# A change to a kernel

A Trainium2 kernel in raw Bass. Each change is traced through the code before it is run; then its result is given, and at the end why.

## The inputs

From the reference program:

~~~python
D_MODEL = 1024
BATCH = 1
SEQ = 512
DEPTH = 2
DEC_BATCH = 8
DEC_SEQ = 1
PAST_LEN = 4096
PAGE_SIZE = 128
N_META = 16
N_MIXERS = 2
N_RET_LAYERS = (DEPTH + 1) // 2
N_CONV_LAYERS = DEPTH // 2
RET_HEADS = 4
RET_DK = D_MODEL // RET_HEADS
RET_DV = 2 * RET_DK
RET_VDIM = RET_HEADS * RET_DV
RET_IN = 2 * D_MODEL + 2 * RET_VDIM
RET_CHUNK = 128
ROPE_BASE = 10000.0
CONV_DIM = D_MODEL
CONV_WIDTH = 3
D_FF = 2816
FFN_CONV_WIDTH = 3
NORM_EPS = 1e-6
GN_EPS = 1e-6
kernel_name = "retnet_shortconv_convffn_decoder_step"
_drawn_inputs = setup_inputs
def setup_inputs(seed: int = 0) -> dict:
    key = jax.random.key(seed)
    ks = jax.random.split(key, 20)
    nrm = jax.random.normal
    f32 = jnp.float32
    return {
        "x_prompt": nrm(ks[0], (BATCH, SEQ, D_MODEL), f32),
        "x_sample": nrm(ks[1], (DEC_BATCH, DEC_SEQ, D_MODEL), f32),
        "state_ret": 0.05 * nrm(ks[2], (N_RET_LAYERS, DEC_BATCH, RET_HEADS, RET_DK, RET_DV), f32),
        "state_conv": nrm(ks[3], (N_CONV_LAYERS, DEC_BATCH, CONV_WIDTH - 1, CONV_DIM), f32),
        "state_ffn": nrm(ks[4], (DEPTH, DEC_BATCH, FFN_CONV_WIDTH - 1, D_FF), f32),
        "meta_tokens": nrm(ks[5], (N_META, D_MODEL), f32),
        "norm_mix": 1.0 + 0.05 * nrm(ks[6], (DEPTH, D_MODEL), f32),
        "norm_ffn": 1.0 + 0.05 * nrm(ks[7], (DEPTH, D_MODEL), f32),
        "norm_final": 1.0 + 0.05 * nrm(ks[8], (D_MODEL,), f32),
        "w_ret_in": nrm(ks[9], (N_RET_LAYERS, D_MODEL, RET_IN), f32) * D_MODEL ** -0.5,
        "w_ret_out": nrm(ks[10], (N_RET_LAYERS, RET_VDIM, D_MODEL), f32) * RET_VDIM ** -0.5,
        "w_sc_in": nrm(ks[11], (N_CONV_LAYERS, D_MODEL, 3 * CONV_DIM), f32) * D_MODEL ** -0.5,
        "w_sc_conv": nrm(ks[12], (N_CONV_LAYERS, CONV_WIDTH, CONV_DIM), f32) * CONV_WIDTH ** -0.5,
        "w_sc_out": nrm(ks[13], (N_CONV_LAYERS, CONV_DIM, D_MODEL), f32) * CONV_DIM ** -0.5,
        "w_ffn_in": nrm(ks[14], (DEPTH, D_MODEL, 2 * D_FF), f32) * D_MODEL ** -0.5,
        "w_ffn_conv": nrm(ks[15], (DEPTH, FFN_CONV_WIDTH, D_FF), f32) * FFN_CONV_WIDTH ** -0.5,
        "b_ffn_conv": 0.02 * nrm(ks[16], (DEPTH, D_FF), f32),
        "w_ffn_out": nrm(ks[17], (DEPTH, D_FF, D_MODEL), f32) * D_FF ** -0.5,
    }
def setup_inputs(seed=0):
    import zlib
    import numpy as np
    out = dict(_drawn_inputs(seed))
    spreads = {}
    factors = {'b_ffn_conv': 3.849}
    for name, (base, spread) in spreads.items():
        noise = np.random.default_rng([zlib.crc32(name.encode()), seed]).standard_normal(out[name].shape)
        drawn = base * np.exp(spread * noise) if base else spread * noise
        out[name] = __import__('jax').numpy.asarray(drawn.astype(out[name].dtype))
    for name, factor in factors.items():
        out[name] = (out[name] * factor).astype(out[name].dtype)
    return out
~~~

## The kernel

This version passes the check below. Parts that the changes do not touch are left out, as marked.

~~~python
from contextlib import ExitStack
import numpy as np
import concourse.bass as bass
from concourse import mybir
F32 = mybir.dt.float32
F32R = mybir.dt.float32r
ACT = mybir.ActivationFunctionType
ALU = mybir.AluOpType
P = 128
D = 1024
KD = D // P
N_META, SEQ, NB = 16, 512, 8
TP = N_META + SEQ
T = TP + NB
HEADS, DK, DV = 4, 256, 512
VDIM = HEADS * DV
DFF = 2816
JF = DFF // P
PAST = 4096
EPS = 1e-6
BLK = [(128 * j, min(128, TP - 128 * j)) for j in range(5)]
PCOL = [0, 528, 928, 1200, 1344]
PTOT = 1360
C_RET = 8
N_RET = T - C_RET
N_SC = T - 12
UNIT = 1024
NR, NS = 2, 4
U_HEAD = 16
U_FFN_IN = [HEADS * U_HEAD, HEADS * U_HEAD + 44 + 22 + 24 + 8]
U_FFN_OUT = [u + 44 for u in U_FFN_IN]
U_SC_IN = U_FFN_OUT[0] + 22
U_SC_OUT = U_SC_IN + 24
U_ALL = U_FFN_OUT[1] + 22
X_SETUP = 6
PAIR_A, PAIR_B = (1, 2), (0, 3)
PAIRS = (PAIR_A, PAIR_B)
DOWN = PAIR_A + PAIR_B
XW_RET = X_SETUP + 8 * HEADS
XW_FFN = [XW_RET + 8, XW_RET + 24]
XW_SC = XW_RET + 16
SEED = 3
FF_STATE, FF_CONV, FF_BIAS, FF_ROWS = 0, 32, 38, 40
D_MIX, D_FFN, D_FINAL, D_CONV, D_STATE, D_ROWS = 0, 2, 4, 5, 8, 24
def build(nc, io):
    ctx = ExitStack()
    def sem(name):
        return ctx.enter_context(nc.semaphore(name))
    def sb(name, shape, dt=F32, scope=ctx):
        return scope.enter_context(nc.sbuf_tensor(name, shape, dt))
    with ctx:
        X = sb("x_res", [P, KD, T])
        with ExitStack() as s0:
            YT = sb("y_t", [P, KD, 520], scope=s0)
        HH = sb("h_hi", [P, KD * T + P], F32R)
        HL = sb("h_lo", [P, KD * T + P], F32R)
        RAW = sb("w_raw", [P, NR, UNIT])
        WH = sb("w_hi", [P, NS, UNIT], F32R)
        WL = sb("w_lo", [P, NS, UNIT], F32R)
        TMP = sb("tmp", [P, 5, T])
        R = sb("rms", [P, T])
        RN = sb("rms_rows", [P, 5])
        CF = sb("ffn_consts", [P, JF, FF_ROWS])
        CD = sb("model_consts", [P, KD, D_ROWS])
        GF = [sb(f"ffn_last{l}", [P, 10, JF]) for l in range(2)]
        GC = sb("conv_last", [P, 10, KD])
        IDENT = sb("ident", [P, P])
        MEAN_D = sb("mean_d", [P, P])
        MEAN_V = sb("mean_v", [P, P])
        EPST = sb("eps", [P, 1])
        SEEDT = sb("seed", [P, 8])
        PS = ctx.enter_context(nc.psum_tensor("ps", [P, 8, 512], F32))
        VSCR = nc.dram_tensor("v_scratch", (NB, DV), F32, kind="Internal").ap()
        with ExitStack() as s1:
            XN = sb("x_rows", [P, 5, D], scope=s1)
            RF = sb("ffn_rows", [FF_ROWS, DFF], scope=s1)
            RD = sb("model_rows", [D_ROWS, D], scope=s1)
        with ExitStack() as s2:
            with ExitStack() as s3:
                VB = sb("v_bcast", [P, NB, DV], scope=s3)
            ZRH = sb("ret_z_hi", [P, 4, N_RET], F32R, scope=s2)
            ZRL = sb("ret_z_lo", [P, 4, N_RET], F32R, scope=s2)
            S = sb("state_ring", [P, 4, 2 * DV], scope=s2)
            KV = sb("kv_out", [P, 2, DV], scope=s2)
            Q = sb("q_rot", [P, 2, T], scope=s2)
            K = sb("k_rot", [P, 2, T], scope=s2)
            V = sb("v_rows", [P, 5, DV], scope=s2)
            KN = sb("k_rows", [P, 5, DK], scope=s2)
            G = sb("gate", [P, 4 * N_RET], scope=s2)
            PR = sb("scores", [P, PTOT], scope=s2)
            O = sb("ret_out", [P, 4, T], scope=s2)
            OS = sb("dec_out_rows", [NB, DV], scope=s2)
            QM = sb("q_masked", [P, 2, NB * NB], scope=s2)
            DEC = sb("decay", [P, TP + 6], scope=s2)
            COS = sb("cos_r", [P, T], scope=s2)
            SIN = sb("sin_r", [P, T], scope=s2)
        with ExitStack() as s4:
            ZH = sb("z_hi", [P, JF, N_SC], F32R, scope=s4)
            ZL = sb("z_lo", [P, JF, N_SC], F32R, scope=s4)
        with ExitStack() as s5:
            YN = sb("y_rows", [P, 5, D], scope=s5)
            STF = [sb(f"ffn_state_rows{l}", [5 * JF, 2, P], scope=s5) for l in range(2)]
            STC = sb("conv_state_rows", [10 * KD, P], scope=s5)
        x_in, rows_in, tab_in = sem("x_in"), sem("rows_in"), sem("tab_in")
# ... lines 105 to 111 left out
        const_ready = sem("const_ready")
        unit_done = sem("unit_done")
        setup_t = sem("setup_t")
        stat_done, rows_stat = sem("stat_done"), sem("rows_stat")
# ... lines 116 to 121 left out
        h_hi, h_sq, rstd, rows_rstd = sem("h_hi_ready"), sem("h_sq"), sem("rstd"), sem("rows_rstd")
        v_ready, kn_ready, kv_ready = sem("v_ready"), sem("kn_ready"), sem("kv_ready")
# ... lines 124 to 127 left out
        lo_ready = sem("lo_ready")
        x_written, tables_ready, cr_ready = sem("x_written"), sem("tables_ready"), sem("cos_r_ready")
        h_lo, ss_sum, r_ready, rn_ready = sem("h_lo_ready"), sem("ss_sum"), sem("r_ready"), sem("rn_ready")
# ... lines 131 to 137 left out
        def halves(ap, a=2):
            return ap.rearrange("p (a n) -> p a n", a=a)
        def slot(s, w):
            return PS[:, 2 * s:2 * s + 2, 0:w]
        def h_cols(t, k, c, n):
            return t[:, k * T + c:k * T + c + n]
# ... lines 144 to 146 left out
        def _(pool):
# ... lines 148 to 158 left out
            pool.memset(SEEDT[:, 2:3], 0.0).then_inc(lo_ready, NR)
            pool.memset(SEEDT[:, 3:4], 0.0).then_inc(up_read, SEED)
            pool.memset(SEEDT[:, 4:5], 0.0).then_inc(sc_read, SEED)
            pool.wait_ge(setup_t, 8)
            pool.memset(QM[:], 0.0).then_inc(const_ready, 1)
        N_CONST = 7
        @block.sync
        def _(sp):
            for b in range(4):
                sp.dma_start(XN[:, b, :], io["x_prompt"][0, P * b:P * (b + 1), :]).then_inc(x_in, 16)
            sp.dma_start(XN[0:16, 4, :], io["meta_tokens"]).then_inc(x_in, 16)
            sp.dma_start(XN[16:24, 4, :], io["x_sample"][:, 0, :]).then_inc(x_in, 16)
            sp.dma_start(RD[D_MIX:D_MIX + 2, :], io["norm_mix"]).then_inc(rows_in, 16)
            sp.dma_start(RD[D_FFN:D_FFN + 2, :], io["norm_ffn"]).then_inc(rows_in, 16)
            sp.dma_start(RD[D_FINAL:D_FINAL + 1, :], io["norm_final"].rearrange("(a d) -> a d", a=1)).then_inc(rows_in, 16)
            sp.dma_start(RD[D_CONV:D_CONV + 3, :], io["w_sc_conv"][0]).then_inc(rows_in, 16)
            sp.dma_start(RD[D_STATE:D_STATE + 16, :], io["state_conv"][0].rearrange("b r d -> (b r) d")).then_inc(rows_in, 16)
            sp.dma_start(RF[0:16, :], io["state_ffn"][0].rearrange("b r d -> (b r) d")).then_inc(rows_in, 16)
            sp.dma_start(RF[16:32, :], io["state_ffn"][1].rearrange("b r d -> (b r) d")).then_inc(rows_in, 16)
            sp.dma_start(RF[FF_CONV:FF_CONV + 6, :], io["w_ffn_conv"].rearrange("l r d -> (l r) d")).then_inc(rows_in, 16)
            sp.dma_start(RF[FF_BIAS:FF_BIAS + 2, :], io["b_ffn_conv"]).then_inc(rows_in, 16)
# ... lines 180 to 188 left out
            def in_heads(h, n):
                c, m = n, U_HEAD
                half = slice((n % 2) * 512, (n % 2) * 512 + 512)
                if n < 4:
                    load(w_in0[0, half, :], h * DK + (n // 2) * D, 256, 4, n, U_HEAD, h)
                elif n < 8:
                    load(w_in0[0, (n - 4) * 256:(n - 3) * 256, :], h * DV + 2 * D, DV, 2, n, U_HEAD, h)
                elif n < 12:
                    load(w_in0[0, half, :], h * DV + (2 * D + VDIM + ((n - 8) // 2) * 256), 256, 4, n, U_HEAD, h)
                else:
                    load(w_out0[0, bass.ds(h * DV, DV), :], (n - 12) * 256, 256, 4, n, U_HEAD, h)
# ... lines 200 to 202 left out
            sp.wait_ge(setup_t, 8)
            sp.dma_start(COS[:], io["cos"]).then_inc(tab_in, 16)
            sp.dma_start(SIN[:], io["sin"]).then_inc(tab_in, 16)
            with sp.Fori(0, HEADS) as h:
                for n in range(6):
                    in_heads(h, n)
                sp.dma_start(DEC[:], io["decay"][bass.ds(h, 1)].rearrange("o p n -> (o p) n")).then_inc(dec_in, 16)
# ... lines 210 to 213 left out
                sp.wait_ge(v_ready, 5 * h + 5)
# ... lines 215 to 235 left out
            def ffn_units(l):
# ... lines 237 to 275 left out
        def _(pe):
            mm = pe.matmul
            def three(s, w, lhs, xh, xl, first, last):
                wh, wl = lhs
                for n, (a, b) in enumerate(((wh, xh), (wh, xl), (wl, xh))):
                    for half in range(2):
                        out = mm(PS[:, 2 * s + half, 0:w], a, b[:, half * w:(half + 1) * w],
                                 start=first and n == 0, stop=last and n == 2)
                return out
            def unit_ready(c, m=0, i=0):
                pe.wait_ge(lo_ready, m * i + (NR + c + 1))
            def lhs_pair(c, kk, e, step=1):
                lo = kk * 256 + (e * P if step == 1 else e)
                hi = lo + P if step == 1 else (kk + 1) * 256
                return WH[:, c % NS, lo:hi:step], WL[:, c % NS, lo:hi:step]
            def pair_of_k(c0, slots, n0, c, w, step=1, m=0, i=0, h_ready=None, between=None):
                for half in range(2):
                    unit_ready(c + half, m, i)
                    for kk in range(4):
                        k = 4 * half + kk
                        if h_ready is not None:
                            pe.wait_ge(h_lo, h_ready + k + 1)
                        for e in range(2):
                            out = three(slots[e], w, lhs_pair(c + half, kk, e, step),
                                        h_cols(HH, k, c0, 2 * w), h_cols(HL, k, c0, 2 * w), k == 0, k == KD - 1)
                    out.then_inc(unit_done, 1)
                    if half == 0 and between is not None:
                        between()
            def statistic(s, ones, src, w):
                for half in range(2):
                    out = mm(PS[:, 2 * s + half, 0:w], ones[:], src[:, half * w:(half + 1) * w], start=True, stop=True)
                return out
            def norm_statistic(norm, x_all, n):
                pe.wait_ge(ss_sum, 7 * (norm + 1))
                pe.wait_ge(x_written, x_all)
                statistic(3, MEAN_D, TMP[:, 2, 0:n], n // 2).then_inc(stat_done, 1)
            pe.wait_ge(const_ready, N_CONST)
            pe.wait_ge(x_in, 16 * 6)
            for b in range(4):
                for k in range(KD):
                    out = pe.transpose(PS[:, 2 * b + k // 4, (k % 4) * P:(k % 4 + 1) * P], XN[:, b, k * P:(k + 1) * P], IDENT[:])
                out.then_inc(setup_t, 1)
            pe.wait_ge(x_written, 1)
            for k in range(KD):
                out = pe.transpose(PS[:, 0, k * 24:(k + 1) * 24], XN[0:24, 4, k * P:(k + 1) * P], IDENT[0:24, 0:24])
            out.then_inc(setup_t, 1)
            pe.wait_ge(rows_in, 16 * 9)
            pe.wait_ge(x_written, 2)
            for k in range(KD):
                out = pe.transpose(PS[:, 2, k * D_ROWS:(k + 1) * D_ROWS], RD[:, k * P:(k + 1) * P], IDENT[0:D_ROWS, 0:D_ROWS])
            out.then_inc(setup_t, 1)
            pe.wait_ge(x_written, 4)
            for j in range(JF):
                at = (j % 11) * FF_ROWS
                out = pe.transpose(PS[:, 4 + 2 * (j // 11), at:at + FF_ROWS], RF[:, j * P:(j + 1) * P],
                                   IDENT[0:FF_ROWS, 0:FF_ROWS])
                if j % 11 == 10:
                    out.then_inc(setup_t, 1)
            pe.wait_ge(ss_sum, 7)
            pe.wait_ge(x_written, X_SETUP)
            pe.wait_ge(tables_ready, 3)
            statistic(0, MEAN_D, TMP[:, 2, :], T // 2).then_inc(stat_done, 1)
            for b in range(5):
                n = min(P, T - b * P)
                out = mm(PS[0:n, 6, b:b + 1], TMP[:, 2, b * P:b * P + n], MEAN_D[:, 0:1], start=True, stop=True)
            out.then_inc(rows_stat, 1)
            pe.wait_ge(rstd, 1)
            pe.wait_ge(rows_rstd, 2)
            def head(h, last):
                pe.wait_ge(x_written, 8 * h + (X_SETUP - 2))
                pair_of_k(0, PAIR_A, h, 0, T // 2, 2, U_HEAD, h, h_ready=0)
                pe.wait_ge(x_written, 8 * h + X_SETUP)
                pair_of_k(0, PAIR_B, h, 2, T // 2, 2, U_HEAD, h)
# ... lines 349 to 371 left out
                for j, (m0, mn) in enumerate(BLK):
                    if j in (0, 1, 3):
                        pe.wait_ge(v_ready, 5 * h + (2, 4, 0, 5)[j])
# ... lines 375 to 451 left out
                for p, kks in ((0, (0, 1)), (1, (0, 1)), (0, (2, 3)), (1, (2, 3)), (2, (0, 1, 2, 3)), (3, (0, 1, 2, 3))):
# ... lines 453 to 464 left out
                    if kks[-1] == 3:
                        out.then_inc(unit_done, 1)
            with pe.Fori(0, HEADS - 1) as h:
                head(h, False)
            head(HEADS - 1, True)
            def ffn(l, norm):
                c0, n_in = (8, 528) if l == 0 else (12, 524)
                w, wo = n_in // 2, (n_in - 4) // 2
                u0 = U_FFN_IN[l]
                x_all = XW_RET if l == 0 else XW_SC
                def body(i, first):
                    if first:
                        pe.wait_ge(x_written, x_all - 2)
                        pair_of_k(c0, PAIR_A, 0, u0, w, h_ready=8 * norm, between=lambda: norm_statistic(norm, x_all, n_in))
                        pe.wait_ge(rstd, norm + 1)
                    else:
                        pe.wait_ge(up_read, 2 * i + (JF * l + SEED))
                        pair_of_k(c0, PAIR_A, 0, u0, w, 1, 4, i)
                        pe.wait_ge(gate_read, 2 * i + JF * l)
                    pair_of_k(c0, PAIR_B, 0, u0 + 2, w, 1, 4, i)
                body(0, True)
                with pe.Fori(1, JF // 2) as i:
                    body(i, False)
                for n in range(22):
                    g, v = divmod(n, 11)
                    c = U_FFN_OUT[l] + n
                    unit_ready(c)
                    order = [(kk, t) for kk in range(2) for t in range(4)]
                    if v == 10:
                        order = [(kk, t) for t in range(4) for kk in range(2)]
                    for kk, t in order:
                        j = 2 * v + kk
                        if g == 0 and t == 0:
                            pe.wait_ge(ff_lo, JF * l + 8 * l + j + 1)
                        if j == 0:
                            if g == 1:
                                pe.wait_ge(x_written, XW_FFN[l] - 8 + t + 1)
                            elif t == 0:
                                pe.wait_ge(up_read, JF * (l + 1) + SEED)
                            elif t >= 2:
                                pe.wait_ge(gate_read, JF * (l + 1) + t - 3)
                        at = kk * 512 + t * P
                        out = three(DOWN[t], wo, (WH[:, c % NS, at:at + P], WL[:, c % NS, at:at + P]),
                                    ZH[:, j, 0:2 * wo], ZL[:, j, 0:2 * wo], j == 0, j == JF - 1)
                        if v == 10 and kk == 1 and t < 3:
                            out.then_inc(down_done, 1)
                    out.then_inc(unit_done, 1)
# ... lines 512 to 581 left out
        def _(act):
            fn = act.activation
            def split_hi(c, m=0, i=0):
                act.wait_ge(unit_done, m * i + (c + 1))
                rounds = c // NR + 1
                act.wait_ge(raw_in[c % NR], (16 * m // NR) * i + 16 * rounds)
                fn(WH[:, c % NS, :], RAW[:, c % NR, :], ACT.Copy).then_inc(hi_ready, 1)
            def norm_tile(k, norm, c, n, g):
                if g is not None:
                    fn(h_cols(HH, k, c, n), X[:, k, c:c + n], ACT.Copy, scale=CD[:, k, g:g + 1]).then_inc(h_hi, 1)
                else:
                    fn(YT[:, k, :], X[:, k, c:c + n], ACT.Copy, scale=CD[:, k, D_FINAL:D_FINAL + 1]).then_inc(y_ready, 1)
                if k >= 2:
                    act.wait_ge(ss_sum, 7 * norm + k - 1)
                fn(TMP[:, k % 2, 0:n], X[:, k, c:c + n], ACT.Square).then_inc(h_sq, 1)
            def root(s, w, dst, done):
                fn(dst, slot(s, w), ACT.Sqrt, bias=EPST[:]).then_inc(done, 1)
            act.wait_ge(const_ready, N_CONST)
            for c in range(NS):
                split_hi(c)
            act.wait_ge(tables_ready, 1)
            act.wait_ge(x_written, X_SETUP)
            for k in range(KD):
                norm_tile(k, 0, 0, T, D_MIX)
            act.wait_ge(stat_done, 1)
            root(0, T // 2, halves(R[:]), rstd)
            act.wait_ge(rows_stat, 1)
            fn(RN[:, 0:4], PS[:, 6, 0:4], ACT.Sqrt, bias=EPST[:]).then_inc(rows_rstd, 1)
            fn(RN[0:24, 4:5], PS[0:24, 6, 4:5], ACT.Sqrt, bias=EPST[0:24, :]).then_inc(rows_rstd, 1)
            def head(h, last):
# ... lines 612 to 615 left out
                for b in range(5):
# ... lines 617 to 675 left out
            with act.Fori(0, HEADS - 1) as h:
                head(h, False)
            head(HEADS - 1, True)
            def ffn(l, norm_no):
                c0, n_in = (8, 528) if l == 0 else (12, 524)
                n_out, u0 = n_in - 4, U_FFN_IN[l]
                def body(i, first):
                    split_hi(u0 + NS, 4, i)
                    split_hi(u0 + 1 + NS, 4, i)
                    if first:
                        act.wait_ge(stat_done, norm_no + 1)
                        root(3, n_in // 2, halves(R[:, c0:]), rstd)
                    for t in range(2):
                        act.wait_ge(up_read, 2 * i + (JF * l + SEED + t + 1))
                        j = 2 * i + t
                        fn(TMP[:, 2 + t, 0:n_out - NB], TMP[:, t, 2:n_out - 6], ACT.Identity,
                           bias=CF[:, bass.ds(j, 1), FF_BIAS + l], scale=CF[:, bass.ds(j, 1), FF_CONV + 3 * l]).then_inc(conv_first, 1)
                        fn(TMP[:, 2 + t, n_out - NB:n_out], CF[:, bass.ds(j, 1), 16 * l:16 * l + NB].rearrange("p o b -> p (o b)"),
                           ACT.Copy).then_inc(conv_first, 1)
                    split_hi(u0 + 2 + NS, 4, i)
                    for t in range(2):
                        act.wait_ge(conv_sum, 4 * i + (2 * JF * l + 3 + t))
                        fn(TMP[:, 2 + t, 0:n_out], TMP[:, 2 + t, 0:n_out], ACT.Silu).then_inc(ff_silu, 1)
                    split_hi(u0 + 3 + NS, 4, i)
                    for t in range(2):
                        act.wait_ge(ff_mul, 2 * i + (JF * l + t + 1))
                        fn(ZH[:, bass.ds(2 * i + t, 1), 0:n_out].rearrange("p o n -> p (o n)"), TMP[:, 2 + t, 0:n_out],
                           ACT.Copy).then_inc(ff_hi, 1)
                body(0, True)
                with act.Fori(1, JF // 2) as i:
                    body(i, False)
# ... lines 707 to 717 left out
            def sc_body(i, first):
                for pair in range(2):
                    for n in range(4):
                        split_hi(U_SC_IN + NS + 6 * pair + n, 12, i)
                        if first and pair == 0 and n == 1:
                            act.wait_ge(stat_done, 3)
                            root(3, N_SC // 2, halves(R[:, 12:]), rstd)
                    for t in range(2):
# ... lines 726 to 760 left out
        def _(dve):
            tt, ts, stt = dve.tensor_tensor, dve.tensor_scalar, dve.scalar_tensor_tensor
            def split_lo(c, m=0, i=0):
                dve.wait_ge(hi_ready, m * i + (NR + c + 1))
                tt(WL[:, c % NS, :], RAW[:, c % NR, :], WH[:, c % NS, :].bitcast(F32), ALU.subtract).then_inc(lo_ready, 1)
            def norm_tile(k, norm, c, n, g):
                if g is not None:
                    dve.wait_ge(h_hi, 8 * norm + k + 1)
                    stt(h_cols(HL, k, c, n), X[:, k, c:c + n], CD[:, k, g:g + 1], h_cols(HH, k, c, n).bitcast(F32),
                        ALU.mult, ALU.subtract).then_inc(h_lo, 1)
                dve.wait_ge(h_sq, 8 * norm + k + 1)
                if k == 1:
                    tt(TMP[:, 2, 0:n], TMP[:, 0, 0:n], TMP[:, 1, 0:n], ALU.add).then_inc(ss_sum, 1)
                elif k > 1:
                    dve.wait_ge(ss_sum, 7 * norm + k - 1)
                    tt(TMP[:, 2, 0:n], TMP[:, 2, 0:n], TMP[:, k % 2, 0:n], ALU.add).then_inc(ss_sum, 1)
            for b in range(4):
                dve.wait_ge(setup_t, b + 1)
                dve.tensor_copy(X[:, :, N_META + b * P:N_META + (b + 1) * P],
                                PS[:, 2 * b:2 * b + 2, :].rearrange("p a (k n) -> p (a k) n", n=P)).then_inc(x_written, 1)
            dve.wait_ge(setup_t, 5)
            v = PS[:, 0, 0:KD * 24].rearrange("p (k n) -> p k n", n=24)
            dve.tensor_copy(X[:, :, 0:N_META], v[:, :, 0:16]).then_inc(x_written, 1)
            dve.tensor_copy(X[:, :, TP:T], v[:, :, 16:24]).then_inc(x_written, 1)
            dve.wait_ge(setup_t, 6)
            dve.tensor_copy(CD[:], PS[:, 2, 0:KD * D_ROWS].rearrange("p (k n) -> p k n", n=D_ROWS)).then_inc(tables_ready, 1)
            for s in range(2):
                dve.wait_ge(setup_t, 7 + s)
                dve.tensor_copy(CF[:, 11 * s:11 * s + 11, :],
                                PS[:, 4 + 2 * s, 0:11 * FF_ROWS].rearrange("p (k n) -> p k n", n=FF_ROWS)).then_inc(tables_ready, 1)
            dve.wait_ge(tables_ready, 3)
            n_prep = 3
            def prepare(dst, s0, s1, w0, w1, bias, n):
                nonlocal n_prep
                a = TMP[:, 3, 0:n * NB].rearrange("p (j b) -> p j b", b=NB)
                c = TMP[:, 4, 0:n * NB].rearrange("p (j b) -> p j b", b=NB)
                wide = [P, n, NB]
                for o, x, y, op in ((a, s0, w0.broadcast_to(wide), ALU.mult), (c, s1, w1.broadcast_to(wide), ALU.mult),
                                    (a, a, c, ALU.add), (dst, a, bias.broadcast_to(wide) if bias is not None else None, ALU.add)):
                    if y is None:
                        dve.tensor_copy(o, x).then_inc(tables_ready, 1)
                    else:
                        tt(o, x, y, op).then_inc(tables_ready, 1)
                    n_prep += 1
                    dve.wait_ge(tables_ready, n_prep)
            for l in range(2):
                st = CF[:, :, 16 * l:16 * l + 16].rearrange("p j (b r) -> p j r b", r=2)
                w0 = FF_CONV + 3 * l
                prepare(CF[:, :, 16 * l:16 * l + NB], st[:, :, 0, :], st[:, :, 1, :], CF[:, :, w0:w0 + 1], CF[:, :, w0 + 1:w0 + 2],
                        CF[:, :, FF_BIAS + l:FF_BIAS + l + 1], JF)
            st = CD[:, :, D_STATE:D_STATE + 16].rearrange("p j (b r) -> p j r b", r=2)
            prepare(CD[:, :, D_STATE:D_STATE + NB], st[:, :, 0, :], st[:, :, 1, :], CD[:, :, D_CONV:D_CONV + 1],
                    CD[:, :, D_CONV + 1:D_CONV + 2], None, KD)
            for c in range(NS):
                split_lo(c)
            for k in range(KD):
                norm_tile(k, 0, 0, T, D_MIX)
            dve.wait_ge(rstd, 1)
            dve.reciprocal(R[:], R[:]).then_inc(r_ready, 1)
            dve.wait_ge(rows_rstd, 2)
# ... lines 821 to 826 left out
            def head(h, last):
                def rotate(dst, slots, scale, at):
                    p0, p1 = slot(slots[0], T // 2), slot(slots[1], T // 2)
                    t0, t1 = TMP[:, 0, :], TMP[:, 1, :]
                    for out, src, tab in ((dst[:, 0, :], p0, COS), (t0, p1, SIN), (dst[:, 1, :], p0, SIN), (t1, p1, COS)):
                        stt(halves(out), src, scale, halves(tab[:]), ALU.mult, ALU.mult).then_inc(rope, 1)
                    dve.wait_ge(rope, 12 * h + (at + 4))
                    tt(dst[:, 0, :], dst[:, 0, :], t0, ALU.subtract).then_inc(rope, 1)
                    tt(dst[:, 1, :], dst[:, 1, :], t1, ALU.add).then_inc(rope, 1)
# ... lines 836 to 858 left out
                for b in range(NB):
# ... lines 860 to 923 left out
            with dve.Fori(0, HEADS - 1) as h:
                head(h, False)
            head(HEADS - 1, True)
# ... lines 927 to 1092 left out
_INS = ["x_prompt", "x_sample", "state_ret", "state_conv", "state_ffn", "meta_tokens", "norm_mix", "norm_ffn",
        "norm_final", "w_ret_in", "w_ret_out", "w_sc_in", "w_sc_conv", "w_sc_out", "w_ffn_in", "w_ffn_conv",
        "b_ffn_conv", "w_ffn_out"]
_OUTS = [("y_prompt", (1, SEQ, D)), ("y_sample", (NB, 1, D)), ("ret_p", (1, 1, HEADS, DK, DV)),
         ("ret_s", (1, NB, HEADS, DK, DV)), ("conv_p", (1, 1, 2, D)), ("conv_s", (1, NB, 2, D)),
         ("ffn_p", (2, 1, 2, DFF)), ("ffn_s", (2, NB, 2, DFF))]
def kernel(**inputs):
# ... lines 1100 to 1102 left out
    arrays, io = {}, {}
    given = {**{n: inputs[n] for n in _INS}, **shape_constants()}
    for name, a in given.items():
        a = np.ascontiguousarray(a)
        arrays[f"in_{name}_dram"] = a
        io[name] = nc.dram_tensor(f"in_{name}_dram", a.shape, mybir.dt.from_np(a.dtype), kind="ExternalInput").ap()
    for name, shape in _OUTS:
        io[name] = nc.dram_tensor(f"out_{name}_dram", shape, F32, kind="ExternalOutput").ap()
# ... lines 1111 to 1114 left out
~~~

## The check

Each version is built for the chip and then run in the instruction-level simulator with its race detector on. The run must end, and the outputs must be finite and agree with the reference within bounds. A version can fail by a data race, a semaphore race, a deadlock, NaN or inf, wrong values, a read of memory that it has not written, or a refusal by the build. The simulator fills memory that was never written with NaN and refuses most reads of bytes that still belong to an earlier tile. The race detector takes semaphore waits and drains, with what follows from them, as order. Queue order serves between TensorE's matmuls and transposes, except in the row-tile case below; on another engine it does not order a compute instruction's write after an earlier compute instruction's read, whatever the distance. It also counts as data races, when nothing orders them, two engines on one PSUM bank and 32-partition quadrant, reads included; two matmuls from different row tiles of one tiling mode into one bank and quadrant; and two Pool instructions in which different Q7 cores both read or both write the same 16 partitions, the cores being counted from each operand's start partition. A wait on an engine's compute instruction covers its earlier compute instructions. Most reads of SBUF or PSUM bytes last written under another tensor's name are refused, padding included.

## Change 1, to the kernel above

~~~diff
--- before.py
+++ after.py
@@ -32,16 +32,19 @@
 U_SC_IN = U_FFN_OUT[0] + 22
 U_SC_OUT = U_SC_IN + 24
 U_ALL = U_FFN_OUT[1] + 22
-X_SETUP = 6
+X_SETUP = KD
 PAIR_A, PAIR_B = (1, 2), (0, 3)
 PAIRS = (PAIR_A, PAIR_B)
 DOWN = PAIR_A + PAIR_B
 XW_RET = X_SETUP + 8 * HEADS
 XW_FFN = [XW_RET + 8, XW_RET + 24]
 XW_SC = XW_RET + 16
+N_CONST = 7
 SEED = 3
 FF_STATE, FF_CONV, FF_BIAS, FF_ROWS = 0, 32, 38, 40
 D_MIX, D_FFN, D_FINAL, D_CONV, D_STATE, D_ROWS = 0, 2, 4, 5, 8, 24
+LATER = D_ROWS - D_FFN
+X_SLOT = (1, 2, 0, 3, 0, 3, 0, 3)
 def build(nc, io):
     ctx = ExitStack()
     def sem(name):
@@ -74,7 +77,8 @@
         with ExitStack() as s1:
             XN = sb("x_rows", [P, 5, D], scope=s1)
             RF = sb("ffn_rows", [FF_ROWS, DFF], scope=s1)
-            RD = sb("model_rows", [D_ROWS, D], scope=s1)
+            RMIX = sb("mix_norm_rows", [2, D], scope=s1)
+            RD = sb("model_rows", [LATER, D], scope=s1)
         with ExitStack() as s2:
             with ExitStack() as s3:
                 VB = sb("v_bcast", [P, NB, DV], scope=s3)
@@ -101,7 +105,8 @@
             YN = sb("y_rows", [P, 5, D], scope=s5)
             STF = [sb(f"ffn_state_rows{l}", [5 * JF, 2, P], scope=s5) for l in range(2)]
             STC = sb("conv_state_rows", [10 * KD, P], scope=s5)
-        x_in, rows_in, tab_in = sem("x_in"), sem("rows_in"), sem("tab_in")
+        mix_in, rows_in, tab_in = sem("mix_in"), sem("rows_in"), sem("tab_in")
+        x_in = [sem(f"x_in{half}") for half in range(2)]
         raw_in = [sem(f"raw_in{r}") for r in range(NR)]
         dec_in = sem("dec_in")
         s_in = [sem(f"s_in{r}") for r in range(4)]
@@ -111,7 +116,7 @@
         head_stored, rows_seen = sem("head_stored"), sem("rows_seen")
         const_ready = sem("const_ready")
         unit_done = sem("unit_done")
-        setup_t = sem("setup_t")
+        mix_t, x_t, rows_t = sem("mix_t"), sem("x_t"), sem("rows_t")
         stat_done, rows_stat = sem("stat_done"), sem("rows_stat")
         score_done, knat_done, kv_done = sem("score_done"), sem("knat_done"), sem("kv_done")
         inner_done, samp_done, ot_done = sem("inner_done"), sem("samp_done"), sem("ot_done")
@@ -159,24 +164,18 @@
             pool.memset(SEEDT[:, 2:3], 0.0).then_inc(lo_ready, NR)
             pool.memset(SEEDT[:, 3:4], 0.0).then_inc(up_read, SEED)
             pool.memset(SEEDT[:, 4:5], 0.0).then_inc(sc_read, SEED)
-            pool.wait_ge(setup_t, 8)
             pool.memset(QM[:], 0.0).then_inc(const_ready, 1)
-        N_CONST = 7
         @block.sync
         def _(sp):
-            for b in range(4):
-                sp.dma_start(XN[:, b, :], io["x_prompt"][0, P * b:P * (b + 1), :]).then_inc(x_in, 16)
-            sp.dma_start(XN[0:16, 4, :], io["meta_tokens"]).then_inc(x_in, 16)
-            sp.dma_start(XN[16:24, 4, :], io["x_sample"][:, 0, :]).then_inc(x_in, 16)
-            sp.dma_start(RD[D_MIX:D_MIX + 2, :], io["norm_mix"]).then_inc(rows_in, 16)
-            sp.dma_start(RD[D_FFN:D_FFN + 2, :], io["norm_ffn"]).then_inc(rows_in, 16)
-            sp.dma_start(RD[D_FINAL:D_FINAL + 1, :], io["norm_final"].rearrange("(a d) -> a d", a=1)).then_inc(rows_in, 16)
-            sp.dma_start(RD[D_CONV:D_CONV + 3, :], io["w_sc_conv"][0]).then_inc(rows_in, 16)
-            sp.dma_start(RD[D_STATE:D_STATE + 16, :], io["state_conv"][0].rearrange("b r d -> (b r) d")).then_inc(rows_in, 16)
-            sp.dma_start(RF[0:16, :], io["state_ffn"][0].rearrange("b r d -> (b r) d")).then_inc(rows_in, 16)
-            sp.dma_start(RF[16:32, :], io["state_ffn"][1].rearrange("b r d -> (b r) d")).then_inc(rows_in, 16)
-            sp.dma_start(RF[FF_CONV:FF_CONV + 6, :], io["w_ffn_conv"].rearrange("l r d -> (l r) d")).then_inc(rows_in, 16)
-            sp.dma_start(RF[FF_BIAS:FF_BIAS + 2, :], io["b_ffn_conv"]).then_inc(rows_in, 16)
+            sp.dma_start(RMIX[:], io["norm_mix"]).then_inc(mix_in, 16)
+            xp, n0, n3 = io["x_prompt"][0], P - N_META, 4 * P - N_META
+            for half in range(2):
+                f = slice(512 * half, 512 * half + 512)
+                sp.dma_start(XN[0:N_META, 0, f], io["meta_tokens"][:, f]).then_inc(x_in[half], 16)
+                sp.dma_start(XN[N_META:P, 0, f], xp[0:n0, f]).then_inc(x_in[half], 16)
+                sp.dma_start(XN[:, 1:4, f], xp[n0:n3, f].rearrange("(b p) d -> p b d", p=P)).then_inc(x_in[half], 16)
+                sp.dma_start(XN[0:16, 4, f], xp[n3:, f]).then_inc(x_in[half], 16)
+                sp.dma_start(XN[16:24, 4, f], io["x_sample"][:, 0, f]).then_inc(x_in[half], 16)
             def load(rows, col, n, shape, c, m=0, i=0):
                 need = m * i + (c + 1)
                 src = rows[:, bass.ds(col, n)]
@@ -200,10 +199,26 @@
             st_in = io["state_ret"][0].rearrange("b h (i e) v -> b h i (e v)", e=2)
             st_out = io["ret_s"][0].rearrange("b h (i e) v -> b h i (e v)", e=2)
             kv_dst = io["ret_p"][0, 0].rearrange("h (i e) v -> h i (e v)", e=2)
-            sp.wait_ge(setup_t, 8)
+            for n in range(NR):
+                in_heads(0, n)
+            at = -D_FFN
+            sp.dma_start(RD[D_FFN + at:D_FFN + at + 2, :], io["norm_ffn"]).then_inc(rows_in, 16)
+            sp.dma_start(RD[D_FINAL + at:D_FINAL + at + 1, :], io["norm_final"].rearrange("(a d) -> a d", a=1)).then_inc(rows_in, 16)
+            sp.dma_start(RD[D_CONV + at:D_CONV + at + 3, :], io["w_sc_conv"][0]).then_inc(rows_in, 16)
+            sp.dma_start(RD[D_STATE + at:D_STATE + at + 16, :], io["state_conv"][0].rearrange("b r d -> (b r) d")).then_inc(rows_in, 16)
+            sp.dma_start(RF[0:16, :], io["state_ffn"][0].rearrange("b r d -> (b r) d")).then_inc(rows_in, 16)
+            sp.dma_start(RF[16:32, :], io["state_ffn"][1].rearrange("b r d -> (b r) d")).then_inc(rows_in, 16)
+            sp.dma_start(RF[FF_CONV:FF_CONV + 6, :], io["w_ffn_conv"].rearrange("l r d -> (l r) d")).then_inc(rows_in, 16)
+            sp.dma_start(RF[FF_BIAS:FF_BIAS + 2, :], io["b_ffn_conv"]).then_inc(rows_in, 16)
+            for n in range(NR, 4):
+                in_heads(0, n)
             sp.dma_start(COS[:], io["cos"]).then_inc(tab_in, 16)
             sp.dma_start(SIN[:], io["sin"]).then_inc(tab_in, 16)
-            with sp.Fori(0, HEADS) as h:
+            def head(h, first):
+                for n in range(4 if first else 0, 6):
+                    in_heads(h, n)
+                if first:
+                    sp.wait_ge(rows_t, 3)
                 for n in range(6):
                     in_heads(h, n)
                 sp.dma_start(DEC[:], io["decay"][bass.ds(h, 1)].rearrange("o p n -> (o p) n")).then_inc(dec_in, 16)
@@ -211,7 +226,7 @@
                     sp.dma_start(S[:, b, :], st_in[b, bass.ds(h, 1)].rearrange("o p n -> (o p) n")).then_inc(s_in[b], 16)
                 for n in range(6, 14):
                     in_heads(h, n)
-                sp.wait_ge(v_ready, 5 * h + 5)
+                sp.wait_ge(v_ready, 5 * h + 1)
                 sp.dma_start(VSCR, V[16:24, 4, :]).then_inc(v_sent, 16)
                 sp.wait_ge(v_sent, 16 * h + 16)
                 sp.dma_start(VB[:], VSCR.partition_broadcast(P)).then_inc(vb_in, 16)
@@ -233,6 +248,9 @@
                 sp.sem_inc(head_stored, 1)
                 for n in range(14, 16):
                     in_heads(h, n)
+            head(0, True)
+            with sp.Fori(1, HEADS) as h:
+                head(h, False)
             def ffn_units(l):
                 w_in, w_out = io["w_ffn_in"][l], io["w_ffn_out"][l]
                 with sp.Fori(0, JF // 2) as i:
@@ -309,43 +327,84 @@
                 pe.wait_ge(ss_sum, 7 * (norm + 1))
                 pe.wait_ge(x_written, x_all)
                 statistic(3, MEAN_D, TMP[:, 2, 0:n], n // 2).then_inc(stat_done, 1)
-            pe.wait_ge(const_ready, N_CONST)
-            pe.wait_ge(x_in, 16 * 6)
-            for b in range(4):
+            def x_tile(k):
+                if k == 0 or k == 4:
+                    pe.wait_ge(x_in[k // 4], 16 * 5)
+                if k == 3:
+                    pe.wait_ge(tables_ready, 1)
+                if k >= 4:
+                    pe.wait_ge(x_written, k - 1)
+                for b in range(5):
+                    n = min(P, T - b * P)
+                    out = pe.transpose(PS[:, 2 * X_SLOT[k] + b // 4, (b % 4) * P:(b % 4) * P + n], XN[0:n, b, k * P:(k + 1) * P],
+                                       IDENT[0:n, 0:n])
+                out.then_inc(x_t, 1)
+            def rows_tiles(which):
+                pe.wait_ge(rows_in, 16 * 8)
+                if which < 2:
+                    pe.wait_ge(x_written, 7)
+                    for j in range(11):
+                        k = 11 * which + j
+                        out = pe.transpose(PS[:, which, j * FF_ROWS:(j + 1) * FF_ROWS], RF[:, k * P:(k + 1) * P],
+                                           IDENT[0:FF_ROWS, 0:FF_ROWS])
+                else:
+                    pe.wait_ge(x_written, 8)
+                    for k in range(KD):
+                        out = pe.transpose(PS[:, 6, k * LATER:(k + 1) * LATER], RD[:, k * P:(k + 1) * P], IDENT[0:LATER, 0:LATER])
+                out.then_inc(rows_t, 1)
+            def first_q():
+                pe.wait_ge(const_ready, N_CONST)
+                pe.wait_ge(mix_in, 16)
                 for k in range(KD):
-                    out = pe.transpose(PS[:, 2 * b + k // 4, (k % 4) * P:(k % 4 + 1) * P], XN[:, b, k * P:(k + 1) * P], IDENT[:])
-                out.then_inc(setup_t, 1)
-            pe.wait_ge(x_written, 1)
-            for k in range(KD):
-                out = pe.transpose(PS[:, 0, k * 24:(k + 1) * 24], XN[0:24, 4, k * P:(k + 1) * P], IDENT[0:24, 0:24])
-            out.then_inc(setup_t, 1)
-            pe.wait_ge(rows_in, 16 * 9)
-            pe.wait_ge(x_written, 2)
-            for k in range(KD):
-                out = pe.transpose(PS[:, 2, k * D_ROWS:(k + 1) * D_ROWS], RD[:, k * P:(k + 1) * P], IDENT[0:D_ROWS, 0:D_ROWS])
-            out.then_inc(setup_t, 1)
-            pe.wait_ge(x_written, 4)
-            for j in range(JF):
-                at = (j % 11) * FF_ROWS
-                out = pe.transpose(PS[:, 4 + 2 * (j // 11), at:at + FF_ROWS], RF[:, j * P:(j + 1) * P],
-                                   IDENT[0:FF_ROWS, 0:FF_ROWS])
-                if j % 11 == 10:
-                    out.then_inc(setup_t, 1)
-            pe.wait_ge(ss_sum, 7)
-            pe.wait_ge(x_written, X_SETUP)
-            pe.wait_ge(tables_ready, 3)
-            statistic(0, MEAN_D, TMP[:, 2, :], T // 2).then_inc(stat_done, 1)
-            for b in range(5):
-                n = min(P, T - b * P)
-                out = mm(PS[0:n, 6, b:b + 1], TMP[:, 2, b * P:b * P + n], MEAN_D[:, 0:1], start=True, stop=True)
-            out.then_inc(rows_stat, 1)
-            pe.wait_ge(rstd, 1)
-            pe.wait_ge(rows_rstd, 2)
-            def head(h, last):
-                pe.wait_ge(x_written, 8 * h + (X_SETUP - 2))
-                pair_of_k(0, PAIR_A, h, 0, T // 2, 2, U_HEAD, h, h_ready=0)
-                pe.wait_ge(x_written, 8 * h + X_SETUP)
-                pair_of_k(0, PAIR_B, h, 2, T // 2, 2, U_HEAD, h)
+                    out = pe.transpose(PS[:, 6, 2 * k:2 * k + 2], RMIX[:, k * P:(k + 1) * P], IDENT[0:2, 0:2])
+                out.then_inc(mix_t, 1)
+                for k in range(4):
+                    x_tile(k)
+                pe.wait_ge(x_written, 2)
+                for k in range(KD):
+                    if k % 4 == 0:
+                        unit_ready(k // 4)
+                    pe.wait_ge(h_lo, k + 1)
+                    for e in range(2):
+                        out = three(PAIR_A[e], T // 2, lhs_pair(k // 4, k % 4, e, 2), h_cols(HH, k, 0, T), h_cols(HL, k, 0, T),
+                                    k == 0, k == KD - 1)
+                    if k % 4 == 3:
+                        out.then_inc(unit_done, 1)
+                    if k < 4:
+                        x_tile(k + 4)
+                    elif k < 7:
+                        rows_tiles(k - 4)
+            def first_k():
+                pe.wait_ge(tables_ready, 3)
+                for e, c in ((0, 2), (0, 3), (1, 2), (1, 3)):
+                    if (e, c) == (0, 3):
+                        pe.wait_ge(ss_sum, 7)
+                        pe.wait_ge(tables_ready, 4)
+                        statistic(3, MEAN_D, TMP[:, 2, :], T // 2).then_inc(stat_done, 1)
+                        for b in range(5):
+                            n = min(P, T - b * P)
+                            out = mm(PS[0:n, 6, 300 + b:301 + b], TMP[:, 2, b * P:b * P + n], MEAN_D[:, 0:1], start=True, stop=True)
+                        out.then_inc(rows_stat, 1)
+                    if (e, c) == (1, 2):
+                        pe.wait_ge(rstd, 1)
+                        pe.wait_ge(rows_rstd, 2)
+                    if e == 0:
+                        unit_ready(c)
+                    for kk in range(4):
+                        k = 4 * (c - 2) + kk
+                        out = three(PAIR_B[e], T // 2, lhs_pair(c, kk, e, 2), h_cols(HH, k, 0, T), h_cols(HL, k, 0, T),
+                                    k == 0, k == KD - 1)
+                    if e == 1:
+                        out.then_inc(unit_done, 1)
+            def head(h, first, last):
+                if first:
+                    first_q()
+                    first_k()
+                else:
+                    pe.wait_ge(x_written, 8 * h + (X_SETUP - 2))
+                    pair_of_k(0, PAIR_A, h, 0, T // 2, 2, U_HEAD, h)
+                    pe.wait_ge(x_written, 8 * h + X_SETUP)
+                    pair_of_k(0, PAIR_B, h, 2, T // 2, 2, U_HEAD, h)
                 banks = [2, 3, 4, 5, 0]
                 pe.wait_ge(rope, 12 * h + 4)
                 for n in range(4, 8):
@@ -371,7 +430,7 @@
                 where = [None, (4, 0), (5, 0), (0, 0), (0, 144)]
                 for j, (m0, mn) in enumerate(BLK):
                     if j in (0, 1, 3):
-                        pe.wait_ge(v_ready, 5 * h + (2, 4, 0, 5)[j])
+                        pe.wait_ge(v_ready, 5 * h + (3, 5, 0, 5)[j])
                     for e in range(2):
                         if j == 0:
                             for half in range(2):
@@ -464,9 +523,10 @@
                             out = three(slots[e], N_RET // 2, lhs_pair(12 + p, kk, e), ZRH[:, kk, :], ZRL[:, kk, :], kk == 0, kk == 3)
                     if kks[-1] == 3:
                         out.then_inc(unit_done, 1)
-            with pe.Fori(0, HEADS - 1) as h:
-                head(h, False)
-            head(HEADS - 1, True)
+            head(0, True, False)
+            with pe.Fori(1, HEADS - 1) as h:
+                head(h, False, False)
+            head(HEADS - 1, False, True)
             def ffn(l, norm):
                 c0, n_in = (8, 528) if l == 0 else (12, 524)
                 w, wo = n_in // 2, (n_in - 4) // 2
@@ -597,23 +657,23 @@
             def root(s, w, dst, done):
                 fn(dst, slot(s, w), ACT.Sqrt, bias=EPST[:]).then_inc(done, 1)
             act.wait_ge(const_ready, N_CONST)
-            for c in range(NS):
-                split_hi(c)
             act.wait_ge(tables_ready, 1)
-            act.wait_ge(x_written, X_SETUP)
             for k in range(KD):
+                act.wait_ge(x_written, k + 1)
                 norm_tile(k, 0, 0, T, D_MIX)
+                if k in (1, 2, 4, 6):
+                    split_hi((1, 2, 4, 6).index(k))
             act.wait_ge(stat_done, 1)
-            root(0, T // 2, halves(R[:]), rstd)
+            root(3, T // 2, halves(R[:]), rstd)
             act.wait_ge(rows_stat, 1)
-            fn(RN[:, 0:4], PS[:, 6, 0:4], ACT.Sqrt, bias=EPST[:]).then_inc(rows_rstd, 1)
-            fn(RN[0:24, 4:5], PS[0:24, 6, 4:5], ACT.Sqrt, bias=EPST[0:24, :]).then_inc(rows_rstd, 1)
-            def head(h, last):
+            fn(RN[:, 0:4], PS[:, 6, 300:304], ACT.Sqrt, bias=EPST[:]).then_inc(rows_rstd, 1)
+            fn(RN[0:24, 4:5], PS[0:24, 6, 304:305], ACT.Sqrt, bias=EPST[0:24, :]).then_inc(rows_rstd, 1)
+            def head(h, first, last):
                 for n in range(7):
                     split_hi(n + NS, U_HEAD, h)
                 act.wait_ge(unit_done, U_HEAD * h + (NS + 8))
                 act.wait_ge(rn_ready, 2)
-                for b in range(5):
+                for b in (4, 0, 1, 2, 3):
                     n = P if b < 4 else 24
                     fn(V[0:n, b, :], PS[0:n, (2, 3, 4, 5, 0)[b], :], ACT.Copy, scale=RN[0:n, b:b + 1]).then_inc(v_ready, 1)
                 split_hi(7 + NS, U_HEAD, h)
@@ -673,18 +733,19 @@
                         for k in (2 * p, 2 * p + 1):
                             act.wait_ge(x_written, XW_RET - 8 + k + 1)
                             norm_tile(k, 1, C_RET, N_RET, D_FFN)
-            with act.Fori(0, HEADS - 1) as h:
-                head(h, False)
-            head(HEADS - 1, True)
+            head(0, True, False)
+            with act.Fori(1, HEADS - 1) as h:
+                head(h, False, False)
+            head(HEADS - 1, False, True)
             def ffn(l, norm_no):
                 c0, n_in = (8, 528) if l == 0 else (12, 524)
                 n_out, u0 = n_in - 4, U_FFN_IN[l]
                 def body(i, first):
                     split_hi(u0 + NS, 4, i)
-                    split_hi(u0 + 1 + NS, 4, i)
                     if first:
                         act.wait_ge(stat_done, norm_no + 1)
                         root(3, n_in // 2, halves(R[:, c0:]), rstd)
+                    split_hi(u0 + 1 + NS, 4, i)
                     for t in range(2):
                         act.wait_ge(up_read, 2 * i + (JF * l + SEED + t + 1))
                         j = 2 * i + t
@@ -719,7 +780,7 @@
                 for pair in range(2):
                     for n in range(4):
                         split_hi(U_SC_IN + NS + 6 * pair + n, 12, i)
-                        if first and pair == 0 and n == 1:
+                        if first and pair == 0 and n == 0:
                             act.wait_ge(stat_done, 3)
                             root(3, N_SC // 2, halves(R[:, 12:]), rstd)
                     for t in range(2):
@@ -774,24 +835,30 @@
                 elif k > 1:
                     dve.wait_ge(ss_sum, 7 * norm + k - 1)
                     tt(TMP[:, 2, 0:n], TMP[:, 2, 0:n], TMP[:, k % 2, 0:n], ALU.add).then_inc(ss_sum, 1)
-            for b in range(4):
-                dve.wait_ge(setup_t, b + 1)
-                dve.tensor_copy(X[:, :, N_META + b * P:N_META + (b + 1) * P],
-                                PS[:, 2 * b:2 * b + 2, :].rearrange("p a (k n) -> p (a k) n", n=P)).then_inc(x_written, 1)
-            dve.wait_ge(setup_t, 5)
-            v = PS[:, 0, 0:KD * 24].rearrange("p (k n) -> p k n", n=24)
-            dve.tensor_copy(X[:, :, 0:N_META], v[:, :, 0:16]).then_inc(x_written, 1)
-            dve.tensor_copy(X[:, :, TP:T], v[:, :, 16:24]).then_inc(x_written, 1)
-            dve.wait_ge(setup_t, 6)
-            dve.tensor_copy(CD[:], PS[:, 2, 0:KD * D_ROWS].rearrange("p (k n) -> p k n", n=D_ROWS)).then_inc(tables_ready, 1)
-            for s in range(2):
-                dve.wait_ge(setup_t, 7 + s)
-                dve.tensor_copy(CF[:, 11 * s:11 * s + 11, :],
-                                PS[:, 4 + 2 * s, 0:11 * FF_ROWS].rearrange("p (k n) -> p k n", n=FF_ROWS)).then_inc(tables_ready, 1)
-            dve.wait_ge(tables_ready, 3)
-            n_prep = 3
+            dve.wait_ge(mix_t, 1)
+            dve.tensor_copy(CD[:, :, 0:D_FFN], PS[:, 6, 0:2 * KD].rearrange("p (k n) -> p k n", n=2)).then_inc(tables_ready, 1)
+            def x_tile(k):
+                dve.wait_ge(x_t, k + 1)
+                dve.tensor_copy(X[:, k, :], PS[:, 2 * X_SLOT[k]:2 * X_SLOT[k] + 2, :].rearrange("p a n -> p (a n)")[:, 0:T]).then_inc(x_written, 1)
+            x_tile(0)
+            for k in range(KD):
+                if k < KD - 1:
+                    x_tile(k + 1)
+                dve.wait_ge(tables_ready, 1)
+                dve.wait_ge(x_written, k + 1)
+                norm_tile(k, 0, 0, T, D_MIX)
+                if k in (1, 2, 4, 6):
+                    split_lo((1, 2, 4, 6).index(k))
+            for which in range(2):
+                dve.wait_ge(rows_t, which + 1)
+                dve.tensor_copy(CF[:, 11 * which:11 * which + 11, :],
+                                PS[:, which, 0:11 * FF_ROWS].rearrange("p (k n) -> p k n", n=FF_ROWS)).then_inc(tables_ready, 1)
+            dve.wait_ge(rows_t, 3)
+            dve.tensor_copy(CD[:, :, D_FFN:], PS[:, 6, 0:KD * LATER].rearrange("p (k n) -> p k n", n=LATER)).then_inc(tables_ready, 1)
+            n_prep = 4
             def prepare(dst, s0, s1, w0, w1, bias, n):
                 nonlocal n_prep
+                dve.wait_ge(tables_ready, n_prep)
                 a = TMP[:, 3, 0:n * NB].rearrange("p (j b) -> p j b", b=NB)
                 c = TMP[:, 4, 0:n * NB].rearrange("p (j b) -> p j b", b=NB)
                 wide = [P, n, NB]
@@ -803,18 +870,15 @@
                         tt(o, x, y, op).then_inc(tables_ready, 1)
                     n_prep += 1
                     dve.wait_ge(tables_ready, n_prep)
-            for l in range(2):
-                st = CF[:, :, 16 * l:16 * l + 16].rearrange("p j (b r) -> p j r b", r=2)
-                w0 = FF_CONV + 3 * l
-                prepare(CF[:, :, 16 * l:16 * l + NB], st[:, :, 0, :], st[:, :, 1, :], CF[:, :, w0:w0 + 1], CF[:, :, w0 + 1:w0 + 2],
-                        CF[:, :, FF_BIAS + l:FF_BIAS + l + 1], JF)
-            st = CD[:, :, D_STATE:D_STATE + 16].rearrange("p j (b r) -> p j r b", r=2)
-            prepare(CD[:, :, D_STATE:D_STATE + NB], st[:, :, 0, :], st[:, :, 1, :], CD[:, :, D_CONV:D_CONV + 1],
-                    CD[:, :, D_CONV + 1:D_CONV + 2], None, KD)
-            for c in range(NS):
-                split_lo(c)
-            for k in range(KD):
-                norm_tile(k, 0, 0, T, D_MIX)
+            def prepare_all():
+                for l in range(2):
+                    st = CF[:, :, 16 * l:16 * l + 16].rearrange("p j (b r) -> p j r b", r=2)
+                    w0 = FF_CONV + 3 * l
+                    prepare(CF[:, :, 16 * l:16 * l + NB], st[:, :, 0, :], st[:, :, 1, :], CF[:, :, w0:w0 + 1],
+                            CF[:, :, w0 + 1:w0 + 2], CF[:, :, FF_BIAS + l:FF_BIAS + l + 1], JF)
+                st = CD[:, :, D_STATE:D_STATE + 16].rearrange("p j (b r) -> p j r b", r=2)
+                prepare(CD[:, :, D_STATE:D_STATE + NB], st[:, :, 0, :], st[:, :, 1, :], CD[:, :, D_CONV:D_CONV + 1],
+                        CD[:, :, D_CONV + 1:D_CONV + 2], None, KD)
             dve.wait_ge(rstd, 1)
             dve.reciprocal(R[:], R[:]).then_inc(r_ready, 1)
             dve.wait_ge(rows_rstd, 2)
@@ -824,7 +888,7 @@
             dve.wait_ge(r_ready, 1)
             tt(COS[:], COS[:], R[:], ALU.mult).then_inc(cr_ready, 1)
             tt(SIN[:], SIN[:], R[:], ALU.mult).then_inc(cr_ready, 1)
-            def head(h, last):
+            def head(h, first, last):
                 def rotate(dst, slots, scale, at):
                     p0, p1 = slot(slots[0], T // 2), slot(slots[1], T // 2)
                     t0, t1 = TMP[:, 0, :], TMP[:, 1, :]
@@ -856,6 +920,8 @@
                 dve.wait_ge(score_done, 3 * h + 3)
                 tt(PR[:, 1200:1344], PS[:, 0, 0:144], DEC[:, 0:144], ALU.mult).then_inc(p_ready, 1)
                 tt(PR[0:16, 1344:1360], PS[0:16, 0, 144:160], DEC[0:16, 0:16], ALU.mult).then_inc(p_ready, 1)
+                if first:
+                    prepare_all()
                 for b in range(NB):
                     dve.wait_ge(s_in[b % 4], 32 * h + 16 * (b // 4 + 1))
                     dve.wait_ge(samp_kv, 16 * h + (2 * b + 2))
@@ -921,9 +987,10 @@
                     if last:
                         for k in (2 * p, 2 * p + 1):
                             norm_tile(k, 1, C_RET, N_RET, D_FFN)
-            with dve.Fori(0, HEADS - 1) as h:
-                head(h, False)
-            head(HEADS - 1, True)
+            head(0, True, False)
+            with dve.Fori(1, HEADS - 1) as h:
+                head(h, False, False)
+            head(HEADS - 1, False, True)
             def ffn(l, norm_no):
                 c0, n_in = (8, 528) if l == 0 else (12, 524)
                 n_out, w, u0 = n_in - 4, n_in // 2, U_FFN_IN[l]
~~~

### Trace

1. Hunks in order.
- Constants: `X_SETUP` 6→8, `N_CONST` moved to module level, `LATER` = 22, `X_SLOT` = (1,2,0,3,0,3,0,3).
- SBUF: RD becomes 22 rows, RMIX (2 rows) is new.
- Semaphores: `mix_in`, two `x_in`, and `mix_t`, `x_t`, `rows_t` in place of `setup_t`.
- Pool: the wait before the QM memset goes.
- SP: XN arrives in two column halves with meta tokens first; units 0 to 3, the constant rows, COS and SIN go out early; the head loop becomes `head(h, first)`.
- PE: `x_tile`, `rows_tiles`, `first_q`, `first_k`; the statistic moves to slot 3 and the row statistic to bank 6, columns 300 to 304.
- ACT: splits are interleaved with norm tiles, `root(3, ...)`, V order (4,0,1,2,3), and two roots move earlier.
- DVE: per-k X copies, later `prepare_all`.

2. XN coverage. T = 16+512+8 = 536. Block 0 takes 16 meta rows and prompt rows 0 to 111; blocks 1 to 3 take 112 to 495 (384 rows); block 4 takes 16 prompt rows and 8 samples, 24 rows in all. `x_tile` reads n = min(128, 536-512) = 24 rows in the last block. Each half increments its own semaphore five times, and `pe.wait_ge(x_in[k // 4], 16 * 5)` closes it.

3. Does the QM memset, now unguarded, land on XN, RF or RD? The s2 tensors reuse s1's space. s1 is 20480+11264+4096+4096 = 39936 bytes. In s2: ZRH+ZRL 16896, S to 33280, KV to 37376, Q to 41664, then K, V, KN, G, PR, O, OS before QM. QM, DEC, COS and SIN all lie past 39936. That placement closes it, and the early COS and SIN loads too. S overlaps RF, but its loads follow `sp.wait_ge(rows_t, 3)`.

4. PSUM in `first_q`. The mix transposes write bank 6; `x_tile(0)` writes banks 2 and 3, `x_tile(1)` 4 and 5, `x_tile(2)` 0 and 1, and `x_tile(3)` 6 and 7 after `tables_ready` 1. `x_tile(4)` returns to slot 0 after `x_written` 3, which covers k=2; `x_tile(7)` waits for 6, covering k=5. PAIR_A matmuls on slots 1 and 2 wait for `x_written` 2. `rows_tiles(0)` and `(1)` use banks 0 and 1 after 7 copies; `rows_tiles(2)` uses bank 6 after 8. `first_k` starts slot 0 after `tables_ready` 3, which covers both CF copies. All close.

5. Progress. ACT splits unit 0 after k=1, DVE likewise; PE needs unit 0 at its k=0 matmul, having already issued X tiles 0 to 3. X tiles 0 and 1 suffice for ACT and DVE to reach that split (DVE also copies X tile 2 first). Units 1, 2 and 3 follow k = 2, 4 and 6. No cycle shows in the printed lines.

6. SP loads. The new code before head 0 runs `for n in range(NR): in_heads(0, n)` (units 0, 1) and `range(NR, 4)` (2, 3). `head(0, True)` runs `range(4, 6)`, waits for `rows_t` 3, and then still reaches the old `for n in range(6): in_heads(h, n)`. Are units loaded twice? That loop is a context line of the diff, not a removed one, so units 0 to 5 of head 0 go out again. In later heads `range(0, 6)` runs twice.

7. What orders the second load of unit 0? The rest of `load` is left out. Its `need = m * i + (c + 1)` is 1 for unit 0 however often it is called, and `lo_ready` starts at NR = 2 and only grows, so a wait on it cannot hold the repeat. The split line reads unit c from `RAW[:, c % NR, :]`, with NR = 2, so units 0, 2 and 4 share slot 0. The first load of unit 4 has been issued; unit 0's repeat would target the same bytes. `rows_t` 3 orders SP after PE transposes, which depend on nothing of unit 4's DMA: no PE matmul before that point uses unit 4. So two DMA writes of RAW slot 0 would be unordered. The Trainium skill's page on DMA states that DMAs on one queue are not ordered in their completion, and only the completion semaphore orders them.

8. Consequences of the repeat. `split_hi(4)` waits `raw_in[0]` ≥ 16*3 = 48, sized for units 0, 2 and 4. With the repeat's 16 in flight beside unit 4's, that count can be met by a mix of the two. ACT and DVE would read slot 0 for unit 4 while unit 0 overwrites it, so wrong weights are possible as well. These come with or after the overwriting itself.

9. Slot 3 statistics in `first_k`, independent of the left-out lines. `statistic(3, MEAN_D, TMP[:, 2, :], T // 2).then_inc(stat_done, 1)` writes banks 6 and 7 and signals. The next five matmuls write `PS[0:n, 6, 300 + b:301 + b]`: bank 6 again. ACT meanwhile has `act.wait_ge(stat_done, 1)` then `root(3, T // 2, halves(R[:]), rstd)`, which reads `PS[:, 6:8, 0:268]`. Does anything hold PE's five matmuls until ACT's read is over? PE's next wait on ACT is `rstd` at (1, 2), after the five. Nothing holds ACT either: its wait on `rows_stat` comes after the root.

10. Are the columns enough to separate them? Columns 0 to 267 and 300 to 304 are disjoint, but the bank is one, and partitions 0 to 127 cover all quadrants in both. The Trainium skill's PSUM page says collisions go by bank and quadrant, not by address. The old code had slot 0 for the statistic and bank 6 for the row sums, so no such overlap existed. This is a PSUM bank conflict between PE writes and an ACT read, on every schedule unordered.

11. Remaining places. V order: sample rows are copied first, so `v_ready` 5h+1 covers `V[16:24, 4, :]`, and (3, 5, 0, 5) shifts the counts for block 4 leading. `prepare_all` uses TMP rows 3 and 4 inside the head, whose other users are partly left out. CD's later columns are written before `tables_ready` 4. The moved roots in `ffn` and `sc_body` keep their `stat_done` waits.

12. Weighing. Two faults stand: the repeated loads onto RAW (a data race, with a semaphore ambiguity following) and the bank 6 conflict between the row-statistic matmuls and the ACT root. Both are unordered accesses to one memory; the second rests wholly on printed lines. A semaphore race report from `raw_in` is the main rival, then wrong values. The forecast is a data race.

Verdict before the run: it fails with a data race (chance of passing: 2 in 100).

### Result

The version failed with a data race.

~~~text
RaceCondition: Single-core race (core 0)
WRITE(w_raw) without proper synchronization with prior op WRITE(w_raw) that updates raw_in0 to 48, but this WRITE only waited on raw_in0 >= 32. Both are SDMA packets (numbered per (queue, engine) ring, over the whole run, in the order their producers registered them): prior is packets on HWDGE queue of SP (qSPDynamicHW) engines 0,1,2,3,4,5,6,7,8,9,10,11,12,13,14,15 (#25 on engine 0); current is packets on HWDGE queue of SP (qSPDynamicHW) engines 0,1,2,3,4,5,6,7,8,9,10,11,12,13,14,15 (#27 on engine 0): same ring (engine 0), but no packet from #25 up to (not including) #27 carries DMB or WB, and [cut]
Prior Instruction I-105 :  SP DMACopy wait:S[lo_ready]>=5 out=[dt.float32@w_raw_set:[[2048, 128], [512, 2], [1, 512]]] in=[dt.float32@in_w_ret_in_dram_set+2048:[[6144, 128], [786432, 2], [1, 512]]] queue=qSPDynamicHW mode=Copy oob_is_err=True cce_op=AluOpType.bypass single_packet=False ant_dge_precooked=True  update:S[raw_in0]+=16
Current Instruction I-112 :  SP DMACopy wait:S[lo_ready]>=1 out=[dt.float32@w_raw_set:[[2048, 128], [256, 4], [1, 256]]] in=[dt.float32@in_w_ret_in_dram_set:[[6144, 128], [786432, 4], [1, 256]]] queue=qSPDynamicHW mode=Copy oob_is_err=True cce_op=AluOpType.bypass single_packet=False ant_dge_precooked=True  update:S[raw_in0]+=16
~~~

## Trying a fix

Steps 6 and 7 found it: I-105 is unit 4's load, raising raw_in0 to 48; I-112, unit 0's repeat, waited lo_ready>=1, covering raw_in0 only to 32. The message is cut. Delete the repeated loop; for steps 9 and 10, issue row sums before the statistic.

~~~diff
--- before.py
+++ after.py
@@ -220,6 +220,4 @@
                 if first:
                     sp.wait_ge(rows_t, 3)
-                for n in range(6):
-                    in_heads(h, n)
                 sp.dma_start(DEC[:], io["decay"][bass.ds(h, 1)].rearrange("o p n -> (o p) n")).then_inc(dec_in, 16)
                 for b in range(4):
@@ -381,9 +379,9 @@
                         pe.wait_ge(ss_sum, 7)
                         pe.wait_ge(tables_ready, 4)
-                        statistic(3, MEAN_D, TMP[:, 2, :], T // 2).then_inc(stat_done, 1)
                         for b in range(5):
                             n = min(P, T - b * P)
                             out = mm(PS[0:n, 6, 300 + b:301 + b], TMP[:, 2, b * P:b * P + n], MEAN_D[:, 0:1], start=True, stop=True)
                         out.then_inc(rows_stat, 1)
+                        statistic(3, MEAN_D, TMP[:, 2, :], T // 2).then_inc(stat_done, 1)
                     if (e, c) == (1, 2):
                         pe.wait_ge(rstd, 1)
~~~

Each unit is loaded once, so the `lo_ready` and `raw_in` counts fit again. ACT's root waits for `stat_done`, now raised after all bank 6 writes; the statistic's start clears bits, not the row sums in columns 300 to 304, and PE returns to slot 3 only after `rstd` and `rows_rstd`. The remaining risk is a hidden fault in left-out lines, such as other users of TMP rows 3 and 4; a pass is likely. Chance of passing: 83 in 100.

The patched version passed the check.

The run confirms that the version passes with the repeated loop gone; the patched version was not run on a chip. The patch cures the fault and keeps the early loads, but ACT's `root` now waits for the five row sums too. That reordering was not tested alone. One correction to the try's cause: `lo_ready>=1` covers no load; the 32 comes from SP's earlier `lo_ready>=5`.

## Why change 1 failed

The deciding rule, in the message and on the Trainium skill's DMA page alike: one ring does not order two DMAs' writes; a completion wait does. Before the change each unit went out once, and its `lo_ready` wait held it until DVE had split the unit last in that slot.

A chip would be exposed too. ACT splits unit 4 only after `stat_done`, which follows `tables_ready` 4 and so `rows_t` 3; the repeats can thus be in flight while it reads. They also add 48 to `raw_in0`, so `split_hi(6)`'s 64 can be met before unit 6 arrives. Wrong weights can follow (not run).

The trace in hindsight. Steps 6 and 7 decided it, and both hold: the loop on a context line, then the constant `need` of 1 against unit 4's slot. Step 7 leaned on the partly left-out `load`; the printed `need` line and I-112 bear it out.

Steps 9 and 10 named a second fault, the row-sum matmuls in bank 6 against ACT's `root(3, ...)`. The message does not show it. The patched version lacks it. The bank rule in step 10 supports that finding; as a separate failure it is not run.

To carry over. When a load loop is split into early and late parts, check that the old loop is gone even where the diff shows it as context, and check that each load's wait covers the last load into the same ring slot and the reads of it.
